# A change to a kernel

A Trainium2 kernel in raw Bass. Each change is traced through the code before it is run; then its result is given, and at the end why.

## The inputs

From the reference program:

~~~python
D_MODEL = 1024
BATCH = 1
SEQ = 256
DEPTH = 1
CHUNK = 64
N_MEM = 256
HEAD_DIM = 64
D_MIX = D_MODEL
FOX_HEADS = D_MIX // 2 // HEAD_DIM
CHK_HEADS = D_MIX // 2 // HEAD_DIM
D_FOX = FOX_HEADS * HEAD_DIM
D_CHK = CHK_HEADS * HEAD_DIM
LEFT_CHUNKS = 8
BAND = (LEFT_CHUNKS + 1) * CHUNK
MAX_REL = 128
N_REL = 2 * MAX_REL + 1
Q_BLOCK = 128
MEM_HEADS = 4
MEM_HEAD_DIM = D_MODEL // MEM_HEADS
D_FF = 4 * D_MODEL
EPS = 1e-6
D_IN = 3 * D_FOX + FOX_HEADS + 3 * D_CHK
GDN_HEAD_K = 128
GDN_HEAD_V = 128
GDN_HEADS = D_MODEL // GDN_HEAD_V
GDN_CONV = 4
GDN_CHUNK = 64
GDN_QK_DIM = GDN_HEADS * GDN_HEAD_K
GDN_V_DIM = GDN_HEADS * GDN_HEAD_V
GDN_CONV_DIM = 2 * GDN_QK_DIM + GDN_V_DIM
ATT_HEAD_DIM = 128
ATT_HEADS = D_MODEL // ATT_HEAD_DIM
ATT_KV_HEADS = 2
ATT_Q_DIM = ATT_HEADS * ATT_HEAD_DIM
ATT_KV_DIM = ATT_KV_HEADS * ATT_HEAD_DIM
IDX_HEADS = 8
IDX_DIM = 64
TOPK_MAX = 256
ROPE_THETA = 500000.0
ROPE_FRACTION = 4
D_FF_2 = 4 * D_MODEL
_drawn_inputs = setup_inputs
def setup_inputs(seed=0):
    out = dict(first_inputs(seed))
    for name, value in second_inputs(seed + 1).items():
        if name != "x":
            out[name + "_2"] = value
    return out
def setup_inputs(seed=0):
    import zlib
    import numpy as np
    out = dict(_drawn_inputs(seed))
    spreads = {}
    factors = {'norm_mix_g_2': 6.238,
     'gdn_norm_g_2': 8.0,
     'q_norm_g_2': 23.12,
     'k_norm_g_2': 22.991,
     'norm_mlp_g_2': 15.334}
    for name, (base, spread) in spreads.items():
        noise = np.random.default_rng([zlib.crc32(name.encode()), seed]).standard_normal(out[name].shape)
        drawn = base * np.exp(spread * noise) if base else spread * noise
        out[name] = __import__('jax').numpy.asarray(drawn.astype(out[name].dtype))
    for name, factor in factors.items():
        out[name] = (out[name] * factor).astype(out[name].dtype)
    return out
~~~

## The kernel

This version passes the check below. Parts that the changes do not touch are left out, as marked.

~~~python
from contextlib import ExitStack
import numpy as np
import concourse.bass as bass
from concourse import mybir
F32 = mybir.dt.float32
F32R = mybir.dt.float32r
ALU = mybir.AluOpType
ACT = mybir.ActivationFunctionType
AX_X = mybir.AxisListType.X
P = 128
S = 256
NT = S // P
D = 1024
KC = D // P
# ... lines 15 to 22 left out
GH, GD = 8, 128
# ... lines 24 to 28 left out
RAW_SLOTS = 4
SPLIT_SLOTS = 3
AHEAD = SPLIT_SLOTS - 1
C_ID, C_CAUSAL, C_ZERO, C_SEL, C_DMASK = 0, 128, 384, 640, 648
C_LEVEL = C_DMASK + P
LEVELS = 7
# ... lines 35 to 38 left out
N_CONST = C_ISIN + NT * IR
# ... lines 40 to 52 left out
    for cc, cs, half in ((C_COS, C_SIN, AR), (C_ICOS, C_ISIN, IR)):
# ... lines 54 to 80 left out
    units, of = [], {}
# ... lines 82 to 95 left out
        of[tag] = of.get(tag, []) + ids
# ... lines 97 to 122 left out
    bank, uses = 0, [0] * 4
# ... lines 124 to 138 left out
    def wait(self, eng, sem, k=1):
        key = (id(eng), id(sem))
        self.seen[key] = self.seen.get(key, 0) + k
        eng.wait_ge(sem, self.seen[key])
def build_program(nc, w, consts, small, rel, out):
    units, of = weight_units(w)
    NU = len(units)
    ctx = ExitStack()
    with ctx:
        def sb(name, shape, dt=F32, at=ctx):
            return at.enter_context(nc.sbuf_tensor("s_" + name, shape, dt))
        def sem(name):
            return ctx.enter_context(nc.semaphore(name))
# ... lines 152 to 154 left out
        w_lo = [sb(f"w_lo{i}", [P, 2048], F32R) for i in range(RAW_SLOTS)]
        w_hi = [sb(f"w_hi{i}", [P, 2048], F32R) for i in range(SPLIT_SLOTS)]
        h_hi = sb("h_hi", [P, KC, S], F32R)
        h_lo = sb("h_lo", [P, KC, S], F32R)
        x = sb("x", [P, NT, D])
        xn = sb("xn", [P, NT, D])
        cst = sb("cst", [P, N_CONST])
# ... lines 162 to 228 left out
        conv_t = sb("conv_t", [P, S], at=b0)
        tanh_c = sb("tanh_c", [P, 2, 512], at=b0)
        b0.close()
        b1 = ExitStack()
        khat = sb("khat", [P, NT, GH, GD], at=b1)
# ... lines 234 to 240 stand in the diff
        sqb = sb("sqb", [P, 2, 512], at=b1)
        b1.close()
        b2 = ExitStack()
        APT = sb("APT", [P, NT, GH, 2, P], at=b2)
        DT = sb("DT", [P, NT, GH, P], at=b2)
        b2.close()
        b3 = ExitStack()
        sb("under_APT", [P, NT * GH * 2 * P], at=b3)
        vnew = sb("vnew", [P, GH, GD], at=b3)
        S1 = sb("S1", [P, GH, GD], at=b3)
        b3.close()
        a0.close()
        a1 = ExitStack()
        khT = sb("khT", [P, NT, GH, P], at=a1)
        kbqT = sb("kbqT", [P, 2, NT, GH, P], at=a1)
# ... lines 256 to 262 stand in the diff
        acc = [ctx.enter_context(nc.psum_tensor(f"acc{i}", [P, 512], F32)) for i in range(4)]
        aux = [ctx.enter_context(nc.psum_tensor(f"aux{i}", [P, 512], F32)) for i in range(4)]
        w_loaded = [sem(f"w_loaded{i}") for i in range(RAW_SLOTS)]
        w_hi_done, w_lo_done, unit_done = sem("w_hi_done"), sem("w_lo_done"), sem("unit_done")
        tile_done = sem("tile_done")
        acc_free = [sem(f"acc_free{i}") for i in range(4)]
        x_in, id_in, gain_in, mem_in, cst_in, small_in, rel_in, gpost_in = [sem(n) for n in (
            "x_in", "id_in", "gain_in", "mem_in", "cst_in", "small_in", "rel_in", "gpost_in")]
        ss_done, rstd_done, diag_done, nt_tr, nt_hi, nt_lo = [sem(n) for n in (
            "ss_done", "rstd_done", "diag_done", "nt_tr", "nt_hi", "nt_lo")]
        ws_hi_done, ws_lo_done, ws_mm, narrow_copied, narrow_done = [sem(n) for n in (
            "ws_hi_done", "ws_lo_done", "ws_mm", "narrow_copied", "narrow_done")]
        set_done, rel_done = sem("set_done"), sem("rel_done")
        gate_v, gate_a, gate_tr, gate_ct, sel_done = [sem(n) for n in ("gate_v", "gate_a", "gate_tr", "gate_ct", "sel_done")]
        sc_done, l_done, p_done, pt_done, ptc_done, pv_done, rinv_done, y_done = [sem(n) for n in (
            "sc_done", "l_done", "p_done", "pt_done", "ptc_done", "pv_done", "rinv_done", "y_done")]
        x_done, relu_done, hid_tr, hid_hi_done, hid_lo_done = [sem(n) for n in (
            "x_done", "relu_done", "hid_tr", "hid_hi_done", "hid_lo_done")]
        mq_tr, mq_copied = sem("mq_tr"), sem("mq_copied")
        stored = sem("stored")
        g2_in, g2_a, g2_g, g2_tr, g2_ct, g2_sel, g2_tm, g2_eg = [sem("g2_" + n) for n in ("in", "a", "g", "tr", "ct", "sel", "tm", "eg")]
        set2_done, ik_done, rope_i, iqT_mm, iqT_copied = [sem(n) for n in (
            "set2_done", "ik_done", "rope_i", "iqT_mm", "iqT_copied")]
        idx_mm, idx_relu, idx_acc, aqk_ss, aqk_rms, aqk_scaled, aqk_done, aT_mm, aT_copied = [sem(n) for n in (
            "idx_mm", "idx_relu", "idx_acc", "aqk_ss", "aqk_rms", "aqk_scaled", "aqk_done", "aT_mm", "aT_copied")]
        conv_done, conv2_done, tanh_done, qkv_done = [sem(n) for n in ("conv_done", "conv2_done", "tanh_done", "qkv_done")]
        gate_tanh, tok_mm, tok_copied, tok_sq, tok_ss, tok_rms, tok_done = [sem(n) for n in (
# ... lines 290 to 299 stand in the diff
        GAIN = {"mem": 0, "mix": 1, "y": 2, "mpre": 3, "memo": None, "ff": 4, "mix2": 5, "merged": None, "mlp2": 6}
        def unit_hi(act, u, q=None):
            if not q:
                act.wait_ge(w_loaded[u % RAW_SLOTS], 16 * (u // RAW_SLOTS + 1))
                if u >= SPLIT_SLOTS:
                    act.wait_ge(unit_done, u - SPLIT_SLOTS + 1)
            cs = slice(0, 2048) if q is None else slice(q * 512, (q + 1) * 512)
            act.activation(w_hi[u % SPLIT_SLOTS][:, cs], w_raw[u % RAW_SLOTS][:, cs], ACT.Copy).then_inc(
                w_hi_done, 4 if q is None else 1)
        def unit_lo(dve, u, q=None):
            dve.wait_ge(w_hi_done, 4 * u + (4 if q is None else q + 1))
            cs = slice(0, 2048) if q is None else slice(q * 512, (q + 1) * 512)
            dve.tensor_tensor(w_lo[u % RAW_SLOTS][:, cs], w_raw[u % RAW_SLOTS][:, cs], w_hi[u % SPLIT_SLOTS][:, cs].bitcast(F32),
                              ALU.subtract).then_inc(w_lo_done, 4 if q is None else 1)
        def narrow_mm(pe, c0, n):
            o, cs = aux[0][0:n, 0:S], slice(c0, c0 + n)
# ... lines 316 to 328 left out
        def unit_mm(pe, u, hi, lo, fresh=None, parts=range(4)):
# ... lines 330 to 340 left out
            wh, wl = w_hi[u % SPLIT_SLOTS], w_lo[u % RAW_SLOTS]
            if q["form"] == "A":
                for kk in parts:
                    split_ready(kk)
                    k = q["k0"] + kk
                    cs = slice(kk * 512, (kk + 1) * 512)
                    chunk_ready(k)
                    for t in range(NT):
                        ts = slice(t * P, (t + 1) * P)
# ... lines 350 to 353 left out
            else:
                for part in parts:
# ... lines 356 to 358 left out
                    for k in range(4 * (part % 2), 4 * (part % 2) + 4):
                        cs = slice(k * 256 + m * P, k * 256 + (m + 1) * P)
# ... lines 361 to 367 left out
        def pair_mm(pe, u, hi, lo, fresh=None, before_t=None):
# ... lines 369 to 373 left out
            for t in range(NT):
                if before_t is not None:
                    before_t(t)
                o, ts = acc[q["banks"][t]][:], slice(t * P, (t + 1) * P)
                for v in (u, u + 1):
                    r = units[v]
                    wh, wl = w_hi[v % SPLIT_SLOTS], w_lo[v % RAW_SLOTS]
                    for kk in range(4):
                        k, cs = r["k0"] + kk, slice(kk * 512, (kk + 1) * 512)
                        if t == 0:
                            pe.wait_ge(w_lo_done, 4 * v + kk + 1)
                        if fresh is not None:
                            pe.wait_ge(nt_lo, fresh + KC * t + k + 1)
                        pe.matmul(o, hi[:, k, ts], wh[:, cs], start=r["first"] and kk == 0, stop=False)
                        pe.matmul(o, hi[:, k, ts], wl[:, cs], start=False, stop=False)
                        i = pe.matmul(o, lo[:, k, ts], wh[:, cs], start=False, stop=r["last"] and kk == 3)
                    if t == NT - 1:
# ... lines 391 to 396 stand in the diff
                v -= 1
            return [(b, n + 1) for b, n in zip(q["banks"], units[v]["before"])]
        def wait_copied(pe, tag):
            for u in of[tag]:
                for b, n in released(u):
                    pe.wait_ge(acc_free[b], n)
# ... lines 403 to 413 left out
        NCOL = {"mem": 0, "mix": 1, "y": 2, "mpre": 3, "ff": 4, "mix2": 5, "mlp2": 6, "p_out": 7, "p_mo": 8, "p_ff2": 9}
# ... lines 415 to 439 left out
        def nt_pe(pe, n, src, banks=range(4)):
# ... lines 441 to 454 left out
        def nt_act(act, n, hi):
            for j in range(4):
                N.wait(act, nt_tr)
                for kk in range(2):
                    k = 2 * j + kk
                    g = 1.0 if GAIN[n] is None else gcol[:, GAIN[n], k:k + 1]
                    act.activation(hi[:, k, :], aux[j][:, kk * S:(kk + 1) * S], ACT.Copy, scale=g).then_inc(nt_hi, 1)
        def nt_dve(dve, n, hi, lo):
            for j in range(4):
                for kk in range(2):
                    k = 2 * j + kk
                    if kk == 0:
                        N.wait(dve, nt_hi, 2)
                    g = 1.0 if GAIN[n] is None else gcol[:, GAIN[n], k:k + 1]
                    dve.scalar_tensor_tensor(lo[:, k, :], aux[j][:, kk * S:(kk + 1) * S], g, hi[:, k, :].bitcast(F32),
                                             ALU.mult, ALU.subtract).then_inc(nt_lo, 1)
# ... lines 471 to 490 left out
        def evac_b(act, u, dst, scale=1.0):
            act.wait_ge(unit_done, u + 1)
            act.activation(dst, acc[units[u]["banks"][0]][:], ACT.Copy, scale=scale).then_inc(acc_free[units[u]["banks"][0]], 1)
        def evac_a(act, u, dsts, scale=1.0):
# ... lines 495 to 725 left out
        def advance_hi(act, u, q=None):
            if u + AHEAD < NU:
                unit_hi(act, u + AHEAD, q)
        def advance_lo(dve, u, q=None):
            if u + AHEAD < NU:
                unit_lo(dve, u + AHEAD, q)
        EVAC_B = {"fq": (fqT, 0.125), "fk": (fkT, 1.0), "cq": (cqT, 0.125), "ck": (ckT, 1.0), "mk": (mkT, 1.0), "mq": (mqT, 0.0625)}
# ... lines 733 to 804 left out
        def both(ap, n=NT):
            return ap.unsqueeze(1).broadcast_to([ap.shape[0], n] + list(ap.shape[1:]))
        g16 = [gate8[:, j, :].rearrange("p (t h) -> p t h", t=NT) for j in range(8)]
        BETA, EG, A_EXP = g16[7], g16[5], gate8[:, 3, 0:8]
# ... lines 809 to 1033 left out
        def gate_act(act, tag, j):
            u = of[tag][j]
            act.wait_ge(unit_done, u + 1)
            base = {"z": 0, "ga": 4, "gb": 8}[tag] + (j // 2) * 2
            for t in range(NT):
                n = base + t
                if n >= 2:
                    wait_read(act, u - 2)
                act.activation(tanh_g[:, n % 2, :], acc[units[u]["banks"][t]][:], ACT.Tanh, scale=0.5).then_inc(gate_tanh, 1)
        def gate_dve(dve, tag, j):
            u = of[tag][j]
            g = j // 2
            cs = slice(g * 512, (g + 1) * 512)
            base = {"z": 0, "ga": 4, "gb": 8}[tag] + 2 * g
# ... lines 1048 to 1058 left out
        def gate_norm_dve(dve, t):
            v = zg[:, t, :].rearrange("p (h d) -> p h d", d=GD)
            dve.tensor_tensor(v, v, both(gq4[:], GH), ALU.mult)
        TOK = [(kind, n, g) for kind in (1, 0, 2) for n in range(NT) for g in range(2)]
        squares = kdec[:].rearrange("p (j h) d -> p j (h d)", j=2)
        def tok_pe(pe, b):
            kind, n, g = TOK[b]
# ... lines 1066 to 1071 left out
        def tok_act(act, b):
            kind, n, g = TOK[b]
# ... lines 1074 to 1078 left out
            dst = {1: khat, 0: qh, 2: vb}[kind][:, n, 4 * g:4 * g + 4, :]
            act.activation(dst, aux[b % 4][:].rearrange("p (h d) -> p h d", h=4), ACT.Copy).then_inc(tok_copied, 1)
        def tok_dve(dve, b):
            kind, n, g = TOK[b]
# ... lines 1083 to 1086 left out
        def tok_rms_pool(pool):
# ... lines 1088 to 1092 left out
            pool.tensor_scalar(hrms[:, 36:52], hrms[:, 36:52], float(GD) ** -0.5, None, ALU.mult).then_inc(tok_rms, 1)
        def per_head(ap):
            return ap.unsqueeze(2).broadcast_to([P, GH, GD])
        def tok_scale_dve(dve, tick):
            dve.wait_ge(tok_rms, 1)
            dve.wait_ge(tok_copied, 12)
            dve.wait_ge(g2_eg, 1)
# ... lines 1100 to 1119 stand in the diff
            for hh in range(4):
                i = pe.transpose(aux[b % 4][:, hh * P:(hh + 1) * P], src[:, n, 4 * g + hh, :], ident())
            i.then_inc(back_mm, 1)
        def back_act(act, b):
            kind, n, g = BACK[b]
            act.wait_ge(back_mm, b + 1)
            dst = khT[:, n, 4 * g:4 * g + 4, :] if kind == 0 else kbqT[:, kind - 1, n, 4 * g:4 * g + 4, :]
            act.activation(dst, aux[b % 4][:].rearrange("p (h s) -> p h s", h=4), ACT.Copy).then_inc(back_copied, 1)
        def dt_pe(pe, b):
            n, g = b // 2, b % 2
            if b == 0:
                pe.wait_ge(back_copied, 12)
                pe.wait_ge(g2_sel, 1)
            for hh in range(4):
                ts = slice(n * P, (n + 1) * P)
                i = pe.matmul(aux[b][:, hh * P:(hh + 1) * P], sel_l[0:40, 4 * g + hh, ts], sel_r[0:40, ts], start=True, stop=True)
            i.then_inc(dt_mm, 1)
        def dt_dve(dve, b):
            n, g = b // 2, b % 2
            dve.wait_ge(dt_mm, b + 1)
            dve.tensor_tensor(DT[:, n, 4 * g:4 * g + 4, :], aux[b][:].rearrange("p (h s) -> p h s", h=4),
                              both(cst[:, C_DMASK:C_DMASK + P], 4), ALU.add).then_inc(dt_add, 1)
# ... lines 1142 to 1146 left out
        def kdec_dve(dve):
            dve.wait_ge(dt_done, 2)
            dve.tensor_tensor(kdec[:], khat[:, 0], DT[:, 0, :, P - 1:P].broadcast_to([P, GH, GD]), ALU.mult).then_inc(kdec_done, 1)
            dve.wait_ge(kdec_done, 1)
        def ap_pe(pe, b):
            n, h = b // 4, 2 * (b % 4)
            if b < 4:
                pe.wait_ge(dt_add, b + 1)
            else:
                pe.wait_ge(ap_done, b - 3)
            for hh in range(2):
                i = pe.matmul(aux[b % 4][:, hh * S:(hh + 1) * S], khT[:, n, h + hh, :], kbqT[:, :, n, h + hh, :], start=True, stop=True)
            i.then_inc(ap_mm, 1)
        def ap_dve(dve, b):
            n, h = b // 4, 2 * (b % 4)
            dve.wait_ge(ap_mm, b + 1)
            dve.wait_ge(dt_done, 2 * n + 1 + (b % 4) // 2)
            for hh in range(2):
                i = dve.tensor_tensor(APT[:, n, h + hh], aux[b % 4][:, hh * S:(hh + 1) * S].rearrange("p (k s) -> p k s", k=2),
                                      both(DT[:, n, h + hh, :]), ALU.mult)
# ... lines 1167 to 1301 stand in the diff
                act.wait_ge(o_ss, 8 * n + 4 * g)
            for hh in range(4):
                c = 52 + 8 * n + 4 * g + hh
                act.activation(junk[:, hh * P:(hh + 1) * P], vb[:, n, 4 * g + hh, :], ACT.Square,
                               accum_out=hsum[:, c:c + 1]).then_inc(o_ss, 1)
        def merge_pool(pool, n, g):
            c = 52 + 8 * n + 4 * g
            pool.wait_ge(o_ss, 8 * n + 4 * (g + 1))
            pool.tensor_scalar(hsum[:, c:c + 4], hsum[:, c:c + 4], 1.0 / GD, EPS, ALU.mult, ALU.add)
            pool.drain()
            pool.tensor_tensor(hrms[:, c:c + 4], hsum[:, c:c + 4], half[:, 0:4], ALU.pow).then_inc(o_rms, 1)
        def merge_dve(dve, n, g):
            dve.wait_ge(o_rms, 2 * n + g + 1)
# ... lines 1315 to 1320 left out
            cs = slice(g * 512, (g + 1) * 512)
            dve.scalar_tensor_tensor(xn[:, n, cs], xn[:, n, cs], 0.5, vb[:, n, 4 * g:4 * g + 4, :].rearrange("p h d -> p (h d)"),
                                     ALU.mult, ALU.add).then_inc(merged_done, 1)
        def plain_add(dve, tag, g, tiles=range(NT)):
            for t in tiles:
                wait_piece(dve, tag, g, t)
                b, cs = units[half_unit(tag, g)]["banks"][t], slice(g * 512, (g + 1) * 512)
# ... lines 1328 to 1331 left out
        GATES = [("z", j) for j in range(4)] + [("ga", j) for j in range(4)] + [("gb", j) for j in range(4)]
# ... lines 1333 to 1338 left out
        def _(sp):
# ... lines 1340 to 1345 left out
            for u in range(NU):
# ... lines 1347 to 1360 left out
                dst = w_raw[u % RAW_SLOTS][:].rearrange("p (c n) -> p c n", c=units[u]["src"].shape[1])
                sp.dma_start(dst, units[u]["src"]).then_inc(w_loaded[u % RAW_SLOTS], 16)
            for g in range(2):
                for t in range(NT):
                    wait_added(sp, "down", g, t)
                    cs = slice(g * 512, (g + 1) * 512)
# ... lines 1367 to 1369 left out
        def _(pool):
# ... lines 1371 to 1376 left out
            pool.tensor_tensor(sel_l[:], sel_a[:].unsqueeze(1).broadcast_to([104, 8, S]),
                               cst[0:104, C_SEL:C_SEL + 8].unsqueeze(2).broadcast_to([104, 8, S]), ALU.mult).then_inc(sel_done, 1)
# ... lines 1379 to 1385 left out
            conv_pool(pool, 0)
            conv_pool(pool, 1)
            aqk_pool(pool)
            for j in range(2, 12):
# ... lines 1390 to 1396 stand in the diff
                rstd_pool(pool, "mlp2", t)
        @block.scalar
        def _(act):
            def x_piece(g, t):
# ... lines 1401 to 1428 left out
            def between(i):
                if i // 4 < len(MEMU):
                    tag, j = MEMU[i // 4]
                    advance_hi(act, of[tag][j], i % 4)
                if i % 4 == 0 and i:
                    evacuate(act, *MEMU[i // 4 - 1])
                if i == len(FOX) // 2 + 3:
                    act.wait_ge(y_done, len(FOX) // 2)
                    for t in range(NT):
                        square(act, "y", 0, t, y[:, t, 0:512])
# ... lines 1439 to 1469 left out
            def between(j):
                if j % 2:
                    advance_hi(act, of["aq"][2 + j // 8], j // 2 % 4)
# ... lines 1473 to 1486 left out
            def between(i):
                for j, q in dsa_parts(i):
                    advance_hi(act, of["qkv"][j], q)
                    if j > 6 and q == 0:
                        qkv_act_in(act, j - 1)
                    if j > 6 and q == 2:
                        qkv_act_tanh(act, j - 3)
# ... lines 1494 to 1496 left out
            def gate_tick(q):
                advance_hi(act, of[GATES[q][0]][GATES[q][1]])
                if gate_pair(q):
                    gate_act(act, *gate_pair(q))
# ... lines 1501 to 1508 left out
            for q in range(4, 7):
                gate_tick(q)
            for b in range(12):
                back_act(act, b)
                if b % 4 == 3:
# ... lines 1514 to 1538 stand in the diff
            wait_added(act, "out2", 1, 0)
            square(act, "mlp2", 1, 0, x[:, 0, 512:D])
            for q in (0, 1):
                advance_hi(act, of["out2"][-1], q)
            wait_added(act, "out2", 1, 1)
            square(act, "mlp2", 1, 1, x[:, 1, 512:D])
            nt_tile_act(act, "mlp2", h_hi, 0, range(KC))
# ... lines 1546 to 1552 left out
        def _(dve):
# ... lines 1554 to 1592 left out
            def between(i):
                if 1 <= i <= 4 * len(MEMU):
                    tag, j = MEMU[(i - 1) // 4]
                    advance_lo(dve, of[tag][j], (i - 1) % 4)
                if i == len(FOX) // 2 + 3:
                    nt_dve_diag(dve, "y", 0)
# ... lines 1599 to 1622 left out
            def between(j):
                if j % 2 == 0 and j or j == NT * IH - 1:
                    q = (j - 1) // 2
                    advance_lo(dve, of["aq"][2 + q // 4], q % 4)
# ... lines 1627 to 1639 left out
            def between(i):
                for j, q in dsa_parts(i - 1) if i else []:
                    advance_lo(dve, of["qkv"][j], q)
                    if q == 1:
                        conv_dve(dve, j - 1)
                    if q == 3:
                        qkv_dve(dve, j - 3)
# ... lines 1647 to 1649 left out
            def gate_tick(q):
                advance_lo(dve, of[GATES[q][0]][GATES[q][1]])
                if gate_pair(q):
                    gate_dve(dve, *gate_pair(q))
# ... lines 1654 to 1660 left out
            def tick():
                gate_tick(ticks[0])
                ticks[0] += 1
            tok_scale_dve(dve, tick)
            for q in range(7, 10):
                gate_tick(q)
            for b in range(4):
                dt_dve(dve, b)
# ... lines 1669 to 1696 stand in the diff
                advance_lo(dve, of["out2"][-1], q)
            plain_add(dve, "out2", 1, [1])
            nt_tile_dve(dve, "mlp2", h_hi, h_lo, 0, range(4))
            nt_dve_diag(dve, "mlp2", 0, [1])
            nt_tile_dve(dve, "mlp2", h_hi, h_lo, 0, range(4, KC))
            for q in (2, 3):
                advance_lo(dve, of["out2"][-1], q)
# ... lines 1704 to 1711 left out
        def _(pe):
            normed = [0]
# ... lines 1714 to 1716 left out
            def mm(tag, *js, hi=h_hi, lo=h_lo, fresh=False, parts=range(4)):
                for j in js or range(len(of[tag])):
                    first = fresh and j < (2 if units[of[tag][j]]["form"] == "A" else 1)
                    unit_mm(pe, of[tag][j], hi, lo, normed[0] - KC if first else None, parts)
# ... lines 1721 to 1758 left out
            def between(i):
                if i // 4 < len(MEMU):
                    tag, j = MEMU[i // 4]
                    mm(tag, j, hi=m_hi, lo=m_lo, parts=[i % 4])
# ... lines 1763 to 1794 left out
            def between(j):
                if j % 2:
                    mm("aq", 2 + j // 8, parts=[j // 2 % 4])
# ... lines 1798 to 1802 left out
            def between(i):
                for j, q in dsa_parts(i):
                    mm("qkv", j, parts=[q])
# ... lines 1806 to 1812 left out
            for b in range(12):
                back_pe(pe, b)
                if b == 3:
                    mm("ga", 3)
                if b == 7:
                    mm("gb", 0)
                if b == 11:
                    mm("gb", 1)
            for b in range(4):
# ... lines 1822 to 1842 stand in the diff
             "g_ff_post", "w_in_2", "w_out_2", "w_mlp_up_2", "w_mlp_down_2"]
def kernel(**inputs):
    import concourse.bacc as _bacc
    from concourse.bass_utils import run_bass_kernel_spmd as _run
# ... lines 1847 to 1859 left out
~~~

## The check

Each version is built for the chip and then run in the instruction-level simulator with its race detector on. The run must end, and the outputs must be finite and agree with the reference within bounds. A version can fail by a data race, a semaphore race, a deadlock, NaN or inf, wrong values, a read of memory that it has not written, or a refusal by the build. The simulator fills memory that was never written with NaN and refuses most reads of bytes that still belong to an earlier tile.

## Change 1, to the kernel above

~~~diff
--- before.py
+++ after.py
@@ -234,7 +234,7 @@
         kb = sb("kb", [P, NT, GH, GD], at=b1)
         qh = sb("qh", [P, NT, GH, GD], at=b1)
         vb = sb("vb", [P, NT, GH, GD], at=b1)
-        kbg = sb("kbg", [P, GH, GD], at=b1)
+        Um1 = sb("Um1", [P, 2, 4, P], at=b1)
         kdec = sb("kdec", [P, GH, GD], at=b1)
         zg = sb("zg", [P, NT, D], at=b1)
         tanh_g = sb("tanh_g", [P, 2, 512], at=b1)
@@ -256,7 +256,7 @@
         a1.close()
         a2 = ExitStack()
         Tm = sb("Tm", [P, 2, 4, P], at=a2)
-        Um = sb("Um", [P, 2, 4, P], at=a2)
+        Um = [sb("Um0", [P, 2, 4, P], at=a2), Um1]
         Bt = sb("Bt", [P, 2, 4, P], at=a2)
         Yb = sb("Yb", [P, 2, 4, P], at=a2)
         a2.close()
@@ -290,10 +290,11 @@
             "gate_tanh", "tok_mm", "tok_copied", "tok_sq", "tok_ss", "tok_rms", "tok_done")]
         back_mm, back_copied, dt_mm, dt_add, dt_done, kdec_done, ap_mm, ap_done = [sem(n) for n in (
             "back_mm", "back_copied", "dt_mm", "dt_add", "dt_done", "kdec_done", "ap_mm", "ap_done")]
-        bt_done, u_done, t_done, y_mm, y_copied, ty_mm, yu_mm = [sem("inv_" + n) for n in (
-            "bt", "u", "t", "y_mm", "y_copied", "ty_mm", "yu_mm")]
-        r_mm, r_copied, qs_mm, qs_done, o_mm, o_done, o_ss, o_rms, merged_done = [sem("out_" + n) for n in (
-            "r_mm", "r_copied", "qs_mm", "qs_done", "o_mm", "o_done", "o_ss", "o_rms", "merged")]
+        bt_done, u_first, t_done, y_mm, y_copied, ty_mm, ut_mm, u_copied = [sem("inv_" + n) for n in (
+            "bt", "u_first", "t", "y_mm", "y_copied", "ty_mm", "ut_mm", "u_copied")]
+        r_mm, r_copied, x_mm, x_scaled, rhs_done, qs_mm, qs_done, v_mm, v_copied, o_mm, o_done, o_ss, o_rms, merged_done = [
+            sem("out_" + n) for n in ("r_mm", "r_copied", "x_mm", "x_scaled", "rhs", "qs_mm", "qs_done", "v_mm", "v_copied",
+                                      "o_mm", "o_done", "o_ss", "o_rms", "merged")]
         def ident():
             return cst[:, C_ID:C_ID + P]
         N = Count()
@@ -391,6 +392,24 @@
                         i.then_inc(unit_done, 1)
                 if t == 0:
                     i.then_inc(tile_done, 1)
+        def banks_free(pe, u):
+            for b, n in zip(units[u]["banks"], units[u]["before"]):
+                if n:
+                    pe.wait_ge(acc_free[b], n)
+        def tile_mm(pe, u, t, hi, lo, fresh=None, parts=range(4)):
+            r = units[u]
+            o, ts = acc[r["banks"][t]][:], slice(t * P, (t + 1) * P)
+            wh, wl = w_hi[u % SPLIT_SLOTS], w_lo[u % RAW_SLOTS]
+            for kk in parts:
+                k, cs = r["k0"] + kk, slice(kk * 512, (kk + 1) * 512)
+                if t == 0:
+                    pe.wait_ge(w_lo_done, 4 * u + kk + 1)
+                if fresh is not None:
+                    pe.wait_ge(nt_lo, fresh + KC * t + k + 1)
+                pe.matmul(o, hi[:, k, ts], wh[:, cs], start=r["first"] and kk == 0, stop=False)
+                pe.matmul(o, hi[:, k, ts], wl[:, cs], start=False, stop=False)
+                i = pe.matmul(o, lo[:, k, ts], wh[:, cs], start=False, stop=r["last"] and kk == 3)
+            return i
         def released(u):
             q, v = units[u], u
             while units[v]["before"] is None:
@@ -1100,20 +1119,16 @@
             for n in range(NT):
                 dve.tensor_tensor(khat[:, n], khat[:, n], per_head(hrms[:, 20 + 8 * n:28 + 8 * n]), ALU.mult).then_inc(tok_done, 1)
                 dve.tensor_tensor(qh[:, n], qh[:, n], per_head(hrms[:, 36 + 8 * n:44 + 8 * n]), ALU.mult).then_inc(tok_done, 1)
-                dve.wait_ge(tok_done, 5 * n + 1)
+                dve.wait_ge(tok_done, 4 * n + 1)
                 dve.tensor_tensor(kb[:, n], khat[:, n], per_head(BETA[:, n, :]), ALU.mult).then_inc(tok_done, 1)
                 tick()
                 dve.tensor_tensor(vb[:, n], vb[:, n], per_head(BETA[:, n, :]), ALU.mult).then_inc(tok_done, 1)
-                dve.wait_ge(tok_done, 5 * n + 3)
-                if n:
-                    dve.tensor_tensor(kbg[:], kb[:, n], per_head(EG[:, n, :]), ALU.mult).then_inc(tok_done, 1)
-                else:
-                    dve.engine_nop().then_inc(tok_done, 1)
+                if n == 0:
                     tick()
         BACK = [(kind, n, g) for kind in range(3) for n in range(NT) for g in range(2)]
         def back_pe(pe, b):
             kind, n, g = BACK[b]
-            pe.wait_ge(tok_done, 5 * n + (1, 3, 2)[kind])
+            pe.wait_ge(tok_done, 4 * n + (1, 3, 2)[kind])
             if b >= 4:
                 pe.wait_ge(back_copied, b - 3)
             src = (khat, kb, qh)[kind]
@@ -1167,135 +1182,166 @@
             i.then_inc(ap_done, 1)
         def level(l):
             return both(cst[:, C_LEVEL + l * P:C_LEVEL + (l + 1) * P], 4)
-        def inv_banks(n, g):
-            free = (0, 1) if units[of["gb"][2]]["banks"][0] else (2, 3)
-            return (acc[free[0]], acc[free[1]]) if g else (aux[2], aux[3])
+        FREE = (0, 1) if units[of["gb"][2]]["banks"][0] else (2, 3)
+        T_BANK = (aux[2], acc[FREE[0]])
+        U_BANK = (aux[3], acc[FREE[1]])
+        R_BANK = tuple(acc[(b + 2) % 4] for b in FREE)
+        def t_event(n, l, g):
+            return 2 * ((LEVELS - 1) * n + l - 1) + g + 1
+        def y_event(n, l, g):
+            return 2 * (LEVELS * n + l) + g + 1
+        def u_event(n, l, g):
+            return 2 * ((LEVELS - 1) * n + l - 2) + g + 1
+        def four(bank):
+            return bank[:].rearrange("p (h s) -> p h s", h=4)
         def inv_pool(pool, n, between):
             for l in range(LEVELS):
                 between(l)
                 for g in range(2):
                     if l == 0:
-                        pool.wait_ge(ap_done, 8)
+                        pool.wait_ge(ap_done, 4 * (n + 1))
                         if n:
-                            pool.wait_ge(y_mm, (LEVELS * n - 1) * 2 + g + 1)
+                            pool.wait_ge(y_mm, y_event(0, LEVELS - 1, g))
                     elif l == 1:
-                        pool.wait_ge(u_done, 2 * LEVELS * n + g + 1)
+                        pool.wait_ge(u_first, 2 * n + g + 1)
                     else:
-                        pool.wait_ge(y_mm, 2 * (LEVELS * n + l - 1) + g + 1)
+                        pool.wait_ge(y_mm, y_event(n, l - 1, g))
                     pool.tensor_tensor(Bt[:, g], APT[:, n, 4 * g:4 * g + 4, 0, :], level(l), ALU.mult).then_inc(bt_done, 1)
+        def inv_first_pe(pe, n):
+            for g in range(2):
+                pe.wait_ge(u_first, 2 * n + g + 1)
+                for hh in range(4):
+                    i = pe.transpose(aux[g][:, hh * P:(hh + 1) * P], Um[n][:, g, hh, :], ident())
+                i.then_inc(y_mm, 1)
+        def inv_tr_pe(pe, n, l, g):
+            pe.wait_ge(t_done, t_event(n, l - 1, g))
+            for hh in range(4):
+                i = pe.transpose(U_BANK[g][:, hh * P:(hh + 1) * P], Tm[:, g, hh, :], ident())
+            i.then_inc(ut_mm, 1)
         def inv_pe(pe, n, between):
-            for l in range(LEVELS):
-                e = LEVELS * n + l
+            for l in range(1, LEVELS):
                 for g in range(2):
-                    if l == 0:
-                        pe.wait_ge(u_done, 2 * e + g + 1)
-                        if n:
-                            pe.wait_ge(r_copied, 6)
-                        for hh in range(4):
-                            i = pe.transpose(aux[g][:, hh * P:(hh + 1) * P], Um[:, g, hh, :], ident())
+                    pe.wait_ge(bt_done, y_event(n, l, g))
+                    if l == 1:
+                        pe.wait_ge(y_copied, y_event(n, 0, g))
                     else:
-                        pe.wait_ge(bt_done, 2 * e + g + 1)
-                        if l == 1:
-                            pe.wait_ge(y_copied, 2 * (e - 1) + g + 1)
-                        else:
-                            pe.wait_ge(t_done, 2 * ((LEVELS - 2) * n + l - 2) + g + 1)
-                        for hh in range(4):
-                            i = pe.matmul(aux[g][:, hh * P:(hh + 1) * P], Bt[:, g, hh, :], Tm[:, g, hh, :], start=True, stop=True)
+                        pe.wait_ge(t_done, t_event(n, l - 1, g))
+                    for hh in range(4):
+                        i = pe.matmul(aux[g][:, hh * P:(hh + 1) * P], Bt[:, g, hh, :], Tm[:, g, hh, :], start=True, stop=True)
                     i.then_inc(y_mm, 1)
-                if l == 0:
-                    continue
+                    if l > 1:
+                        inv_tr_pe(pe, n, l, g)
                 between(2 * (l - 1))
                 for g in range(2):
-                    pe.wait_ge(y_copied, 2 * e + g + 1)
-                    ty, yu = inv_banks(n, g)
-                    pe.wait_ge(u_done, 2 * (e - 1) + g + 1)
+                    pe.wait_ge(y_copied, y_event(n, l, g))
+                    if l > 1:
+                        pe.wait_ge(u_copied, u_event(n, l, g))
                     if n == 0 and l == 1 and g:
                         for b, count in released(of["gb"][1]):
                             pe.wait_ge(acc_free[b], count)
-                    if l < LEVELS - 1:
-                        for hh in range(4):
-                            i = pe.matmul(ty[:, hh * P:(hh + 1) * P], Um[:, g, hh, :], Yb[:, g, hh, :], start=True, stop=True)
-                        i.then_inc(ty_mm, 1)
                     for hh in range(4):
-                        i = pe.matmul(yu[:, hh * P:(hh + 1) * P], Yb[:, g, hh, :], Um[:, g, hh, :], start=True, stop=True)
-                    i.then_inc(yu_mm, 1)
+                        i = pe.matmul(T_BANK[g][:, hh * P:(hh + 1) * P], Um[n][:, g, hh, :], Yb[:, g, hh, :], start=True, stop=True)
+                    i.then_inc(ty_mm, 1)
                 between(2 * (l - 1) + 1)
-        def inv_act(act, n, between):
+        def inv_act_u(act, n, l, g):
+            act.wait_ge(ut_mm, u_event(n, l, g))
+            act.activation(Um[n][:, g], four(U_BANK[g]), ACT.Copy).then_inc(u_copied, 1)
+        def inv_act(act, n, after):
             for l in range(LEVELS):
-                between(l)
-                e = LEVELS * n + l
                 for g in range(2):
-                    act.wait_ge(y_mm, 2 * e + g + 1)
+                    act.wait_ge(y_mm, y_event(n, l, g))
                     dst = Tm if l == 0 else Yb
-                    act.activation(dst[:, g], aux[g][:].rearrange("p (h s) -> p h s", h=4), ACT.Copy).then_inc(y_copied, 1)
-        def inv_dve(dve, n, between):
-            for l in range(LEVELS):
-                between(l)
-                e = LEVELS * n + l
+                    act.activation(dst[:, g], four(aux[g]), ACT.Copy).then_inc(y_copied, 1)
+                    if l > 1:
+                        inv_act_u(act, n, l, g)
+                after(l)
+        def inv_first_dve(dve, n):
+            for g in range(2):
+                dve.wait_ge(bt_done, y_event(n, 0, g))
+                dve.tensor_tensor(Um[n][:, g], both(cst[:, C_ID:C_ID + P], 4), Bt[:, g], ALU.subtract).then_inc(u_first, 1)
+        def inv_dve(dve, n, after):
+            for l in range(1, LEVELS):
                 for g in range(2):
-                    if l == 0:
-                        dve.wait_ge(bt_done, 2 * e + g + 1)
-                        if n:
-                            dve.wait_ge(r_copied, 2)
-                        dve.tensor_tensor(Um[:, g], both(cst[:, C_ID:C_ID + P], 4), Bt[:, g], ALU.subtract).then_inc(u_done, 1)
-                        continue
-                    if l < LEVELS - 1:
-                        dve.wait_ge(ty_mm, 2 * ((LEVELS - 2) * n + l - 1) + g + 1)
-                        dve.tensor_tensor(Tm[:, g], Tm[:, g], inv_banks(n, g)[0][:].rearrange("p (h s) -> p h s", h=4), ALU.subtract).then_inc(t_done, 1)
-                    dve.wait_ge(yu_mm, 2 * ((LEVELS - 1) * n + l - 1) + g + 1)
-                    dve.tensor_tensor(Um[:, g], Um[:, g], inv_banks(n, g)[1][:].rearrange("p (h s) -> p h s", h=4), ALU.subtract).then_inc(u_done, 1)
-        wTn = kbqT[:, 1, 0]
+                    dve.wait_ge(ty_mm, t_event(n, l, g))
+                    dve.tensor_tensor(Tm[:, g], Tm[:, g], four(T_BANK[g]), ALU.subtract).then_inc(t_done, 1)
+                after(l)
         def heads(pe, bank, g, f):
             for hh in range(4):
-                parts = f(4 * g + hh, hh)
-                for j, (a, b) in enumerate(parts):
-                    i = pe.matmul(bank[:, hh * P:(hh + 1) * P], a, b, start=j == 0, stop=j == len(parts) - 1)
+                a, b = f(4 * g + hh, hh)
+                i = pe.matmul(bank[:, hh * P:(hh + 1) * P], a, b, start=True, stop=True)
             return i
-        def res_pe(pe, n):
-            base = 6 * n
-            pe.wait_ge(u_done, 2 * LEVELS * (n + 1))
-            if n == 0:
-                pe.wait_ge(kdec_done, 1)
-                for g in range(2):
-                    heads(pe, aux[g], g, lambda h, hh: [(Um[:, g, hh, :], vb[:, 0, h, :])]).then_inc(r_mm, 1)
-                for g in range(2):
+        def res_pe(pe, k):
+            for g in range(2):
+                if k == 0:
+                    pe.wait_ge(u_copied, u_event(0, LEVELS, g))
+                    heads(pe, R_BANK[g], g, lambda h, hh: (Um[0][:, g, hh, :], vb[:, 0, h, :])).then_inc(r_mm, 1)
+                if k == 1:
                     pe.wait_ge(r_copied, g + 1)
-                    heads(pe, aux[2 + g], g, lambda h, hh: [(APT[:, 0, h, 1, :], vnew[:, h, :])]).then_inc(r_mm, 1)
-                for g in range(2):
-                    heads(pe, aux[g], g, lambda h, hh: [(kdec[:, h, :], vnew[:, h, :])]).then_inc(r_mm, 1)
-            else:
-                for g in range(2):
-                    heads(pe, aux[g], g, lambda h, hh: [(kbg[:, h, :], Um[:, g, hh, :])]).then_inc(r_mm, 1)
-                for g in range(2):
-                    heads(pe, aux[2 + g], g, lambda h, hh: [(kbqT[:, 1, 1, h, :], S1[:, h, :])]).then_inc(qs_mm, 1)
-                for g in range(2):
-                    pe.wait_ge(r_copied, base + g + 1)
-                    heads(pe, aux[g], g, lambda h, hh: [(Um[:, g, hh, :], vb[:, 1, h, :]), (wTn[:, h, :], S1[:, h, :])]).then_inc(r_mm, 1)
-                for g in range(2):
-                    pe.wait_ge(r_copied, base + 2 + g + 1)
+                    heads(pe, R_BANK[g], g, lambda h, hh: (APT[:, 0, h, 1, :], vnew[:, h, :])).then_inc(r_mm, 1)
+                if k == 2:
+                    pe.wait_ge(kdec_done, 1)
+                    pe.wait_ge(r_copied, 2 + g + 1)
+                    heads(pe, R_BANK[g], g, lambda h, hh: (kdec[:, h, :], vnew[:, h, :])).then_inc(r_mm, 1)
+                if k == 3:
+                    pe.wait_ge(r_copied, 4 + g + 1)
+                    heads(pe, R_BANK[g], g, lambda h, hh: (kbqT[:, 0, 1, h, :], S1[:, h, :])).then_inc(x_mm, 1)
+                if k == 4:
+                    pe.wait_ge(x_scaled, g + 1)
+                    heads(pe, R_BANK[g], g, lambda h, hh: (kbqT[:, 1, 1, h, :], S1[:, h, :])).then_inc(qs_mm, 1)
+                if k == 5:
+                    pe.wait_ge(u_copied, u_event(1, LEVELS, g))
+                    pe.wait_ge(rhs_done, g + 1)
                     pe.wait_ge(qs_done, g + 1)
-                    heads(pe, aux[2 + g], g, lambda h, hh: [(APT[:, 1, h, 1, :], vnew[:, h, :])]).then_inc(o_mm, 1)
-        def res_act(act, n):
-            dst = [(vnew, 1.0), (vb[:, 0], 1.0), (S1, 1.0)] if n == 0 else [(wTn, -1.0), (vnew, 1.0)]
-            base = 6 * n
-            for k, (d, s) in enumerate(dst):
-                for g in range(2):
-                    act.wait_ge(r_mm, base + 2 * k + g + 1)
-                    bank = aux[g] if n or k != 1 else aux[2 + g]
-                    act.activation(d[:, 4 * g:4 * g + 4, :], bank[:].rearrange("p (h d) -> p h d", h=4), ACT.Copy, scale=s).then_inc(r_copied, 1)
-        def res_dve(dve):
+                    heads(pe, R_BANK[g], g, lambda h, hh: (Um[1][:, g, hh, :], vb[:, 1, h, :])).then_inc(v_mm, 1)
+                if k == 6:
+                    pe.wait_ge(v_copied, g + 1)
+                    heads(pe, aux[2 + g], g, lambda h, hh: (APT[:, 1, h, 1, :], vnew[:, h, :])).then_inc(o_mm, 1)
+        def res_act(act, k):
+            d = (vnew, vb[:, 0], S1)[k]
+            for g in range(2):
+                act.wait_ge(r_mm, 2 * k + g + 1)
+                act.activation(d[:, 4 * g:4 * g + 4, :], four(R_BANK[g]), ACT.Copy).then_inc(r_copied, 1)
+        def vnew_act(act):
+            for g in range(2):
+                act.wait_ge(v_mm, g + 1)
+                act.activation(vnew[:, 4 * g:4 * g + 4, :], four(R_BANK[g]), ACT.Copy).then_inc(v_copied, 1)
+        def decayed(dve, g):
+            return EG[:, 1, 4 * g:4 * g + 4].unsqueeze(2).broadcast_to([P, 4, GD])
+        def sq4(g):
+            return sqb[:, g, :].rearrange("p (h d) -> p h d", h=4)
+        def rhs_dve(dve):
+            for g in range(2):
+                dve.wait_ge(x_mm, g + 1)
+                dve.tensor_tensor(sq4(g), four(R_BANK[g]), decayed(dve, g), ALU.mult).then_inc(x_scaled, 1)
+            for g in range(2):
+                dve.wait_ge(x_scaled, g + 1)
+                dve.tensor_tensor(vb[:, 1, 4 * g:4 * g + 4, :], vb[:, 1, 4 * g:4 * g + 4, :], sq4(g), ALU.subtract).then_inc(rhs_done, 1)
+        def qs_dve(dve):
             for g in range(2):
                 dve.wait_ge(qs_mm, g + 1)
-                dve.tensor_tensor(sqb[:, g, :].rearrange("p (h d) -> p h d", h=4), aux[2 + g][:].rearrange("p (h d) -> p h d", h=4),
-                                  EG[:, 1, 4 * g:4 * g + 4].unsqueeze(2).broadcast_to([P, 4, GD]), ALU.mult).then_inc(qs_done, 1)
+                dve.wait_ge(rhs_done, g + 1)
+                dve.tensor_tensor(sq4(g), four(R_BANK[g]), decayed(dve, g), ALU.mult).then_inc(qs_done, 1)
+        def o_dve(dve):
             for g in range(2):
                 dve.wait_ge(o_mm, g + 1)
                 dve.wait_ge(qs_done, g + 1)
-                dve.tensor_tensor(vb[:, 1, 4 * g:4 * g + 4, :], aux[2 + g][:].rearrange("p (h d) -> p h d", h=4),
-                                  sqb[:, g, :].rearrange("p (h d) -> p h d", h=4), ALU.add).then_inc(o_done, 1)
+                dve.tensor_tensor(vb[:, 1, 4 * g:4 * g + 4, :], four(aux[2 + g]), sq4(g), ALU.add).then_inc(o_done, 1)
+        def mg_pe(pe, t, g):
+            pe.wait_ge(merged_done, 2 * t + g + 1)
+            for c in range(4):
+                k = 4 * g + c
+                i = pe.transpose(aux[g][:, c * P:(c + 1) * P], xn[:, t, k * P:(k + 1) * P], ident())
+            i.then_inc(nt_tr, 1)
+        def mg_act(act, t, g):
+            N.wait(act, nt_tr)
+            act.activation(h_hi[:, 4 * g:4 * g + 4, t * P:(t + 1) * P], four(aux[g]), ACT.Copy).then_inc(nt_hi, 4)
+        def mg_dve(dve, t, g):
+            N.wait(dve, nt_hi, 4)
+            hs = (slice(None), slice(4 * g, 4 * g + 4), slice(t * P, (t + 1) * P))
+            dve.tensor_tensor(h_lo[hs], four(aux[g]), h_hi[hs].bitcast(F32), ALU.subtract).then_inc(nt_lo, 4)
         def merge_act(act, n, g):
             if n == 0:
-                act.wait_ge(r_copied, 3 + g)
+                act.wait_ge(r_copied, 2 + g + 1)
             else:
                 act.wait_ge(o_done, g + 1)
             if 8 * n + 4 * g:
@@ -1390,7 +1436,7 @@
                 conv_pool(pool, j)
             tok_rms_pool(pool)
             inv_pool(pool, 0, lambda l: None)
-            inv_pool(pool, 1, lambda l: merge_pool(pool, 0, l - 3) if l in (3, 4) else None)
+            inv_pool(pool, 1, lambda l: merge_pool(pool, 0, l - 5) if l in (5, 6) else None)
             merge_pool(pool, 1, 0)
             merge_pool(pool, 1, 1)
             for t in range(NT):
@@ -1514,25 +1560,36 @@
                     gate_tick(7 + b // 4)
             for b in range(4):
                 dt_act(act, b)
-            def between(l):
-                if l == 1:
+            def after(l):
+                if l == 0:
                     gate_tick(10)
-                if l == 3:
+                if l == 2:
                     gate_tick(11)
+                if l == 4:
+                    gate_act(act, *GATES[11])
+            inv_act(act, 0, after)
+            for g in range(2):
+                inv_act_u(act, 0, LEVELS, g)
+            def after(l):
+                if l < 3:
+                    res_act(act, l)
+                if l in (3, 4):
+                    merge_act(act, 0, l - 3)
                 if l == 5:
-                    gate_act(act, *GATES[11])
-            inv_act(act, 0, between)
-            res_act(act, 0)
-            def between(l):
-                if l in (1, 2):
-                    merge_act(act, 0, l - 1)
-            inv_act(act, 1, between)
-            res_act(act, 1)
+                    advance_hi(act, of["out2"][0])
+            inv_act(act, 1, after)
+            mg_act(act, 0, 0)
+            for g in range(2):
+                inv_act_u(act, 1, LEVELS, g)
+            mg_act(act, 0, 1)
+            vnew_act(act)
             for g in range(2):
                 merge_act(act, 1, g)
-            nt_act(act, "merged", h_hi)
-            for u in of["out2"][:-1]:
-                advance_hi(act, u)
+            for g in range(2):
+                mg_act(act, 1, g)
+            for q in range(4):
+                advance_hi(act, of["out2"][1], q)
+            advance_hi(act, of["out2"][2])
             for t in range(NT):
                 wait_added(act, "out2", 0, t)
                 square(act, "mlp2", 0, t, x[:, t, 0:512])
@@ -1669,28 +1726,40 @@
             kdec_dve(dve)
             for b in range(8):
                 ap_dve(dve, b)
-            def between(l):
-                if l == 1:
-                    gate_tick(10)
+            def after(l):
+                if l == 2:
+                    gate_norm_dve(dve, 0)
                 if l == 3:
                     gate_tick(11)
+                if l == 4:
+                    gate_norm_dve(dve, 1)
                 if l == 5:
                     gate_dve(dve, *GATES[11])
-            inv_dve(dve, 0, between)
-            def between(l):
-                if l in (1, 2):
-                    gate_norm_dve(dve, l - 1)
+            inv_first_dve(dve, 0)
+            gate_tick(10)
+            inv_dve(dve, 0, after)
+            def after(l):
+                if l == 2:
+                    rhs_dve(dve)
+                if l == 3:
+                    qs_dve(dve)
                 if l in (4, 5):
                     merge_dve(dve, 0, l - 4)
-            inv_dve(dve, 1, between)
-            res_dve(dve)
+                if l == 5:
+                    advance_lo(dve, of["out2"][0])
+            inv_first_dve(dve, 1)
+            inv_dve(dve, 1, after)
+            for g in range(2):
+                mg_dve(dve, 0, g)
+            o_dve(dve)
             for g in range(2):
                 merge_dve(dve, 1, g)
-            nt_dve(dve, "merged", h_hi, h_lo)
-            for u in of["out2"][:-2]:
-                advance_lo(dve, u)
+            for g in range(2):
+                mg_dve(dve, 1, g)
+            for q in range(4):
+                advance_lo(dve, of["out2"][1], q)
             plain_add(dve, "out2", 0)
-            advance_lo(dve, of["out2"][-2])
+            advance_lo(dve, of["out2"][2])
             plain_add(dve, "out2", 1, [0])
             nt_dve_diag(dve, "mlp2", 0, [0])
             for q in (0, 1):
@@ -1822,21 +1891,44 @@
                 dt_pe(pe, b)
             for b in range(8):
                 ap_pe(pe, b)
+            for part in (0, 1):
+                mm("gb", 2, parts=[part])
+            FILL = {0: (2, 2), 1: (2, 3), 2: (3, 0), 4: (3, 1), 5: (3, 2), 6: (3, 3)}
             def between(slot):
-                if slot < 8:
-                    mm("gb", 2 + slot // 4, parts=[slot % 4])
+                if slot in FILL:
+                    j, part = FILL[slot]
+                    mm("gb", j, parts=[part])
+            inv_first_pe(pe, 0)
             inv_pe(pe, 0, between)
+            for g in range(2):
+                inv_tr_pe(pe, 0, LEVELS, g)
+            inv_first_pe(pe, 1)
+            wait_copied(pe, "gb")
             res_pe(pe, 0)
-            wait_copied(pe, "gb")
-            inv_pe(pe, 1, lambda slot: None)
-            res_pe(pe, 1)
-            pe.wait_ge(r_copied, 10)
-            for g in range(2):
-                pe.wait_ge(merged_done, NT + g + 1)
-                nt_pe(pe, "merged", xn, (2 * g, 2 * g + 1))
-            normed[0] += KC
-            mm("out2", 0, 1, fresh=True)
-            pair_mm(pe, of["out2"][-2], h_hi, h_lo)
+            inv_pe(pe, 1, lambda slot: res_pe(pe, {1: 1, 2: 2, 3: 3, 4: 4}[slot]) if slot in (1, 2, 3, 4) else None)
+            for g in range(2):
+                mg_pe(pe, 0, g)
+            for g in range(2):
+                inv_tr_pe(pe, 1, LEVELS, g)
+            u0, u1, u2, u3 = of["out2"]
+            fresh = normed[0]
+            normed[0] += NT * KC
+            res_pe(pe, 5)
+            banks_free(pe, u0)
+            tile_mm(pe, u0, 0, h_hi, h_lo, fresh, (0, 1))
+            res_pe(pe, 6)
+            tile_mm(pe, u0, 0, h_hi, h_lo, fresh, (2, 3))
+            tile_mm(pe, u1, 0, h_hi, h_lo, fresh)
+            banks_free(pe, u2)
+            tile_mm(pe, u2, 0, h_hi, h_lo, fresh)
+            mg_pe(pe, 1, 0)
+            tile_mm(pe, u0, 1, h_hi, h_lo, fresh, (0, 1))
+            mg_pe(pe, 1, 1)
+            tile_mm(pe, u0, 1, h_hi, h_lo, fresh, (2, 3)).then_inc(unit_done, 1)
+            tile_mm(pe, u1, 1, h_hi, h_lo, fresh).then_inc(unit_done, 1)
+            tile_mm(pe, u3, 0, h_hi, h_lo, fresh).then_inc(tile_done, 1)
+            tile_mm(pe, u2, 1, h_hi, h_lo, fresh).then_inc(unit_done, 1)
+            tile_mm(pe, u3, 1, h_hi, h_lo, fresh).then_inc(unit_done, 1)
             hidden_head("up")
             hidden_mm("down")
 _STREAMED = ["x", "mem", "w_in", "w_mk", "w_mv", "w_out", "w_mq", "w_mo", "w_ff1", "w_ff2", "g_mix_post", "g_mem_post",
~~~

### Trace

1. Hunks in order.
   - `kbg` becomes `Um1` in `b1`, the same 4 KiB per partition.
   - `Um` becomes `[Um0, Um1]`, with `Um0` second in `a2`.
   - Semaphores: `u_done` and `yu_mm` go; `u_first`, `ut_mm`, `u_copied`, `x_mm`, `x_scaled`, `rhs_done`, `v_mm` and `v_copied` come.
   - `banks_free` and `tile_mm` are added.
   - `tok_done` counts 4 per tile; `kbg` is no longer written.
   - The inversion transposes `Tm` into `Um` through `U_BANK`; residuals use `R_BANK`; `res_pe` has stages 0 to 6.
   - `mg_*` replaces the merged transpose.
   - The pool, act, dve and pe schedules are rearranged, with out2 done per tile.

2. `tok_done`. Per `n` the increments are khat, qh, kb, vb, so 4. `back_pe` waits for `4 * n + (1, 3, 2)[kind]`: for n=1 these are 5, 7 and 6, which are khat, kb and qh. The DVE wait `4 * n + 1` covers khat. The counts agree.

3. SBUF overlays. In `b1`, khat is at 0–8 KiB, kb 8–16, qh 16–24, vb 24–32, Um1 32–36. In `b2`, APT takes 0–16 and DT 16–24; in `b3`, vnew and S1 take 16–24. `Um1` therefore touches neither APT, DT, vnew, S1 nor vb. vnew and S1 overwrite DT only after all `ap_dve` calls, since `Um[0]` follows them on DVE and everything later depends on `u_first`.

4. The `a1`/`a2` overlay. `a1.close()` comes directly before `a2`, so both start at one base. `a1`: khT 0–8 KiB; kbqT 8–24, split as `[0,0]` 8–12, `[0,1]` 12–16, `[1,0]` 16–20, `[1,1]` 20–24. `a2`: Tm 0–4, Um0 4–8, Bt 8–12, Yb 12–16. Yb covers exactly `kbqT[:, 0, 1]`. The old residual read only `kbqT[:, 1, 1]` and `wTn = kbqT[:, 1, 0]`, both above 16 KiB.

5. Does the new code read the overlaid part late? Stage 3 of `res_pe` issues `heads(pe, R_BANK[g], g, lambda h, hh: (kbqT[:, 0, 1, h, :], S1[:, h, :])).then_inc(x_mm, 1)`. It is called from slot 3 of `inv_pe(pe, 1, ...)`, the second `between` of l=2. By then `inv_act` has run `dst = Tm if l == 0 else Yb` for n=0, l=1 to 6, and for n=1, l=1 and 2. `back_act` wrote kbqT once, long before, and no line restores it. The stationary operand is therefore Yb of n=1, l=2, not the transposed kb of tile 1.

6. Is that read racing or ordered? In l=2 the PE waits `y_copied` at `y_event(1,2,g)` = 2·9+g+1 = 19, 20 before the ty matmuls, and slot 3 follows. The next write of Yb (l=3) waits `y_mm` 21, 22, which the PE emits after x_mm. The Trainium skill states that matmuls start and complete in program order. So the read is ordered on both sides: finite, written bytes with the wrong meaning.

7. Other users of the overlay. Bt at n=0 waits `ap_done` 4; it covers `kbqT[:, 0, 0]`, read only by `ap_pe` b<4, whose results `ap_dve` has consumed by then. `Um0` and Tm cover khT; they are written after all eight `ap_dve` calls. Yb first overwrites after `u_first`, so the AP reads of tile 1 are over.

8. Does the inversion chain deadlock? `y_event` runs 1–14 for n=0 and 15–28 for n=1; `t_event` 1–12 and 13–24; `u_event` 1–12 and 13–24. ut_mm is emitted for l=2 to 7 (l=7 by the separate loop), six levels by two groups, which matches. The transpose at l waits `t_event(n, l-1)`, and DVE emits it from ty at l-1, issued earlier on PE. Bt at l waits y_mm at l-1 for l of 2 and up. No cycle is seen here.

9. PSUM reuse. `aux[g]` is rewritten at l>1 after t_done of l-1, itself after `y_copied` of l-1. `U_BANK` is rewritten after the PE's wait on the preceding `u_copied`; at n=1, l=2 `res_pe(0)` has waited `u_event(0,7)` = 11, 12. `T_BANK[1]` and `U_BANK[1]` open after `released(of["gb"][1])`. `R_BANK` opens after `wait_copied(pe, "gb")`. Its successive stages wait `r_copied` 1–6, `x_scaled`, `qs_done` and `v_copied`. These are closed.

10. Fill slots. gb 2 takes parts 0, 1, then slots 0 and 1; gb 3 takes slots 2, 4, 5, 6. Act's `after(4)` waits for gb 3 after copying l=4; slot 6 lies after the l=4 y matmuls and transposes on PE, so it can arrive. `gate_tick(11)` in `after(2)` needs gb 2 done, which slot 1 supplies. Lines inside the gate helpers are left out and are not guessed at.

11. Residual pairing. DVE `after(2)` waits `x_mm` from slot 3, and PE's slot 4 waits `x_scaled`, produced there. `qs_dve` in `after(3)` rewrites `sqb` after `rhs_done`. `merge_pool` at l=5, 6 waits o_ss 4 and 8, which act supplies in `after(3)` and `after(4)`; DVE merges in `after(4)` and `after(5)`. There is no loop back.

12. out2. `unit_hi` for unit u3 waits until u0 is done; PE finishes u0 tile 1 before u3 tile 0. `banks_free` for u0 follows `res_pe(5)`, which waits the last `u_copied`; u2 follows `v_copied`. Increments of unit_done stay in order u0, u1, u2, u3. The acc banks and weight slots hold. The operands are legal: GpSimd is given no PSUM, and each matmul output is 512 columns or fewer per bank.

13. Consequence of step 5. The product goes to `sqb`, is scaled by `decayed`, and is subtracted from `vb[:, 1]` in `rhs_dve`; then `Um[1]` times it gives the second tile's vnew, and so o, the merge, out2 and the output. A correction term of tile 1 is built from an inversion temporary, so tokens 128–255 are computed from the wrong matrix. Nothing masks it.

14. Weighing. The one fault found is certain on every schedule: stage 3 reads kbqT under bytes that Yb took over. Since it is ordered, a race report is unlikely, and since the bytes were written and this is plain aliasing by address, a never-written read is unlikely. Large values blowing up to inf is less likely than finite error. The forecast is wrong values.

Verdict before the run: it gives wrong values (chance of passing: 4 in 100).

### Result

The version read memory that it had not written, or went out of bounds.

~~~text
RuntimeError: Attempt to read data for sbuf tensor s_kbqT (id: 94) accessed memory that's potentially conflicting with
  - s_Yb (line 149, 
~~~

## Trying a fix

Steps 4 and 5 found this: `s_kbqT` is stage 3's operand `kbqT[:, 0, 1]`, and `s_Yb` holds its bytes, 12–16 KiB. The message is cut after line 149. Yb must move to the now dead `kbqT[:, 1, 0]`, at 16–20 KiB.

~~~diff
--- before.py
+++ after.py
@@ -259,4 +259,5 @@
         Um = [sb("Um0", [P, 2, 4, P], at=a2), Um1]
         Bt = sb("Bt", [P, 2, 4, P], at=a2)
+        sb("under_kbT", [P, GH * P], at=a2)
         Yb = sb("Yb", [P, 2, 4, P], at=a2)
         a2.close()
~~~

The unwritten 4 KiB pad, the device that `under_APT` already uses, keeps `kbqT[:, 0, 1]` intact. Yb then covers `kbqT[:, 1, 0]`, last read by `ap_pe` for b below 4, before any Yb write. `a2` ends at 20 KiB, inside the 24 KiB of `a1`, and `kbqT[:, 1, 1]` stays clear. The remaining risk is a second fault in the rearranged schedule or a left-out helper. Chance of passing: 88 in 100.

The patched version passed the check.

The run confirms that the pad removes the conflict and that the check finds no second fault; the patched version was not run on a chip. This cures the fault: stage 3 now reads the transposed `kb`. No wait is added and nothing of the change is given up. The try's "must move to" is too strong: a `Yb` wholly above 24 KiB, if space allows, would clear `kbqT` too.

## Why change 1 failed

The simulator refuses most reads through one tensor of bytes that another has since written, however well ordered. Before the change the residual stages read, of `kbqT`, only `kbqT[:, 1, 1]` and `kbqT[:, 1, 0]`, both above the overlay; the latter was `wTn`, rewritten before its use. A chip would be harmed: by the code, the matmul would use inversion temporaries as its operand (not run).

The trace in hindsight. Steps 4 and 5 reached the real cause, and their byte counts hold. Step 14 failed: "since the bytes were written and this is plain aliasing by address, a never-written read is unlikely". It weighed only memory that was never written, assuming that the simulator otherwise returns whatever the address holds. The check "refuses most reads of bytes that still belong to an earlier tile", and the result shows that this refusal also covers bytes that a later tensor has taken. The aliasing that step 4 laid out is what triggers it, so the run stopped before any output existed to compare.

Step 13's path through `sqb`, `vb[:, 1]` and out2 describes a run without that refusal; it was not reached. Step 6 rightly found the read ordered on both sides, which removes a race but not the ownership test. The patched version passed with the schedule of steps 8 to 12 unaltered.

To carry over. When a change adds a late read of a buffer whose stack scope was closed and reallocated, lay out both scopes in bytes and see whether a later tensor has written that slice since it was last written through the buffer. Under this check, most such reads are refused as an ownership error before values are compared, even when they are fully ordered.
